# A change to a kernel

A Trainium2 kernel in raw Bass. Each change is traced through the code before it is run; then its result is given, and at the end why.

## The inputs

From the reference program:

~~~python
D_MODEL = 1024
BATCH = 1
SEQ = 512
DEPTH = 1
DEC_BATCH = 8
DEC_SEQ = 1
PAST_LEN = 2048
PAGE_SIZE = 128
D_RNN = 1280
RNN_BLOCKS = 16
RNN_BW = D_RNN // RNN_BLOCKS
CONV_W = 4
LRU_C = 8.0
N_HEADS = 16
N_KV = 4
HEAD_DIM = 64
GROUP = N_HEADS // N_KV
WINDOW = 128
ROPE_THETA = 10000.0
Q_W = N_HEADS * HEAD_DIM
KV_W = N_KV * HEAD_DIM
PEER_HEADS = 8
N_KEYS = 128
N_EXPERTS = N_KEYS * N_KEYS
PEER_DK = 256
PEER_DHALF = PEER_DK // 2
PEER_TOPK = 16
PEER_HK = PEER_HEADS * PEER_TOPK
PEER_CHUNK = 64
EPS = 1e-6
NEG = -1e30
IN_SPLITS = [D_RNN, 2 * D_RNN, 2 * D_RNN + Q_W, 2 * D_RNN + Q_W + KV_W,
             2 * D_RNN + Q_W + 2 * KV_W, 2 * D_RNN + Q_W + 2 * KV_W + D_MODEL]
D_IN = 2 * D_RNN + Q_W + 2 * KV_W + 2 * D_MODEL
kernel_name = "hybrid_rglru_swa_peer_decode_step"
~~~

The reference program's inputs, by name, type and shape:

~~~text
x_prompt: float32 [1, 512, 1024]
x_sample: float32 [8, 1, 1024]
state_conv: float32 [1, 8, 3, 1280]
state_rnn: float32 [1, 8, 1280]
cache_win_k: float32 [1, 8, 128, 4, 64]
cache_win_v: float32 [1, 8, 128, 4, 64]
c_prompt: float32 [1, 1024]
c_sample: float32 [8, 1024]
g_norm1: float32 [1, 1024]
g_norm2: float32 [1, 1024]
g_final: float32 [1024]
w_mod: float32 [1, 1024, 6144]
b_mod: float32 [1, 6144]
w_in: float32 [1, 1024, 6144]
conv_w: float32 [1, 4, 1280]
conv_b: float32 [1, 1280]
w_a: float32 [1, 16, 80, 80]
b_a: float32 [1, 1280]
w_i: float32 [1, 16, 80, 80]
b_i: float32 [1, 1280]
lam: float32 [1, 1280]
w_rnn_out: float32 [1, 1280, 1024]
sinks: float32 [1, 16]
w_attn_out: float32 [1, 1024, 1024]
w_out: float32 [1, 1024, 1024]
w_pq: float32 [1, 1024, 2048]
sub_keys: float32 [1, 8, 2, 128, 128]
u_tab: float32 [1, 16384, 1024]
v_tab: float32 [1, 16384, 1024]
~~~

## The kernel

This version passes the check below. Parts that the changes do not touch are left out, as marked.

~~~python
from contextlib import ExitStack
import concourse.bass as bass
from concourse import mybir
F32 = mybir.dt.float32
F32R = mybir.dt.float32r
U32 = mybir.dt.uint32
BF16 = mybir.dt.bfloat16
ALU = mybir.AluOpType
ACT = mybir.ActivationFunctionType
AX = mybir.AxisListType
P = 128
D = 1024
# ... lines 13 to 25 left out
TILES = SEQ // P
# ... lines 27 to 29 left out
PH, NKEYS, TOPK = 8, 128, 16
# ... lines 31 to 33 left out
SLOT = 8
# ... lines 35 to 41 left out
for _name, _w in (("ident", P), ("ones", P), ("mask", 2 * P), ("cos", N), ("sin", N), ("iota", TOPK),
                  ("gsel", NKV), ("turn", P), ("sel16", P), ("selT", P), ("zeros", P)):
# ... lines 44 to 54 left out
CP = CT * P
W = CP + NB
TOK = (CP, W)
# ... lines 58 to 61 left out
for _name, _w in (("ident", P), ("ones", P), ("mask", 2 * P), ("iota", TOPK), ("gsel", NKV), ("turn", P), ("sel16", P),
# ... lines 63 to 72 left out
COST = []
# ... lines 74 to 78 left out
MODS = {"first": [("mod", 0), ("mod", 1)], "second": [("mod", 2), ("mod", 3)] + [("modT", i) for i in range(4)],
        ("xr", 2): [("mod", 4)], ("xr", 4): [("modT", 4)], ("xr", 6): [("mod", 5)], ("xr", 8): [("modT", 5)],
        ("v", CT - 1): [("mod", 6)], ("band", RC - 1): [("modT", 6), ("mod", 7)], ("turn", QK_THEN[-2]): [("modT", 7)],
        "scores": [("mod", 8)], ("o", 0): [("modT", 8), ("mod", 9)], ("o", 1): [("modT", 9)],
        "norm": [("mod", 10), ("mod", 11)], "rows": [("modT", 10), ("modT", 11)]}
def _plan():
    def product(ch, name, i=0, pieces=(), cost=0.0):
        NO[ch, name, i] = len(NO)
        COST.append(cost)
# ... lines 88 to 102 left out
    def chunk(ch):
# ... lines 104 to 112 left out
        for c in QK_FIRST:
            block(ch, "qk", c)
            if last is not None:
                product(ch, "turn", last, (), 0.45)
            last = c
        band(ch, 1)
        for c in QK_THEN:
            block(ch, "qk", c)
            product(ch, "turn", last, (), 0.45)
            mods(ch, ("turn", last))
            last = c
        product(ch, "turn", last, (), 0.45)
# ... lines 125 to 181 left out
SPLIT_NO = {p: n for n, p in enumerate(q for q in PIECES if q[0] == 0 and q[1] in ("gate_r", "gate_a", "attn", "out"))}
NSPLIT, NHI = len(SPLIT_NO), 3
# ... lines 184 to 186 left out
    slot, nth, after, last, count, place = {}, {}, {}, {}, {}, [0, 0]
# ... lines 188 to 200 left out
GROUPS = 2 * HEADS
PARTS = 4
SAMPLE_HEAD = HEADS - PH
SAMPLE_GROUP = 2 * SAMPLE_HEAD
ORDER = list(range(TILES - 1)) + [TILES, TILES - 1]
LAST_GROUP = [2 * PH * (t + 1) - 1 for t in range(TILES - 1)] + [SAMPLE_GROUP, GROUPS]
def _group(g):
    head, part = divmod(g, 2) if g <= SAMPLE_GROUP else (SAMPLE_HEAD + 1 + (g - SAMPLE_GROUP - 1) // 2, (g - SAMPLE_GROUP - 1) % 2)
    return head, part, next(o for o, last in enumerate(LAST_GROUP) if g <= last)
GROUP = [_group(g) for g in range(GROUPS + 1)]
FIRST_GROUP = [next(g for g, (head, _, _) in enumerate(GROUP) if head == h) for h in range(HEADS + 1)]
TURN_NO = [g if g < SAMPLE_GROUP else g - 1 for g in range(GROUPS + 1)]
RANK_FROM = [PARTS * g - 2 * PARTS + 2 * int(h in (1, 2)) for h, g in enumerate(FIRST_GROUP)]
STAGE_AT = [f + 1 if h in (1, 2, CT * PH) else f - 1 for h, f in enumerate(RANK_FROM)]
HALF_WAY = NO[1, "keys", 0] + 1
HALF_QUARTER = PARTS * (2 * PH * CT - 2)
LAST_QUARTER = HALF_QUARTER + 20
U_SLOTS = V_SLOTS = SLOT * (GROUPS + 1)
# ... lines 219 to 225 stand in the diff
    share = [4 + len(slots) for slots in V_AT]
    for (lo, hi), quarters in (((PEER_FROM, HALF_WAY), HALF_QUARTER), ((HALF_WAY, NPRODUCTS), LAST_QUARTER - HALF_QUARTER)):
        total, spent, at = sum(COST[lo:hi]), 0.0, lo
        begun = len(limits) // parts
        gathers = [share[begun + i // parts] for i in range(quarters * parts)]
        for i in range(quarters * parts):
            goal = total * sum(gathers[:i + 1]) / sum(gathers)
            while at < hi and spent + COST[at] / 2 <= goal:
                spent += COST[at]
                at += 1
            limits.append(at)
        limits[-1] = hi
    return limits
def _v_slots():
    quarters, done, k = [], 0, 0
    window = PARTS * 2 * PH * CT
    while done < V_SLOTS:
        early = V_FIRST * max(0, min(k, V_TURN) - V_LAG) + V_SECOND * max(0, min(k, window) - V_TURN)
        before = V_FIRST * (V_TURN - V_LAG) + V_SECOND * (window - V_TURN)
        late = (V_SLOTS - before) * max(0, k - window) / (U_QUARTERS + V_LAG + 1 - window)
        known = SLOT * ((k - V_LAG) // PARTS + 1) if k >= V_LAG else 0
        goal = min(int(early + late), known, V_SLOTS, done + 4)
        quarters.append(list(range(done, goal)))
        done = max(done, goal)
        k += 1
    return quarters
V_AT = _v_slots()
MIDDLE = _limits(2)[0::2]
LIMITS = _limits(2)[1::2]
# ... lines 255 to 261 stand in the diff
V_BEFORE = [max([e for e in range(g) if (e in IN_U_PLACE) == (g in IN_U_PLACE)], default=None) for g in range(GROUPS + 1)]
V_NTH = [sum(1 for e in range(g + 1) if (e in IN_U_PLACE) == (g in IN_U_PLACE)) for g in range(GROUPS + 1)]
BANK_FROM = -(-(LAST_QUARTER + 1 - DOTS_LAG) // PARTS)
BANK_OF = {CT: 1, CT + 1: 0, CT + 2: 1}
BANK_AT = {CT: LAST_QUARTER, CT + 1: LAST_QUARTER + 1, CT + 2: PARTS * (LAST_GROUP[CT] + 1) + DOTS_LAG + 1}
U_FILLS = [len(range(j, U_SLOTS, UPLACES)) for j in range(SLOT)]
U_LAST = [range(j, U_SLOTS, UPLACES)[-1] for j in range(SLOT)]
A_H = 0
A_XC = A_H + 2 * CW
# ... lines 271 to 279 left out
A_TURN = A_SPREAD + NTURN * SLOT * 32
# ... lines 281 to 283 left out
A_END = A_HOT + 2 * TOPK * TOPK
# ... lines 285 to 294 left out
def peer_program(nc, X, Wd, O):
    ctx = ExitStack()
    with ctx:
        def sb(name, shape, dt=F32):
            return ctx.enter_context(nc.sbuf_tensor(name, shape, dt))
        def sem(name):
            return ctx.enter_context(nc.semaphore(name))
        def rounded(name, at, n):
            with ExitStack() as place:
                if at:
                    place.enter_context(nc.sbuf_tensor(name + "_before", [P, at], F32))
                return place.enter_context(nc.sbuf_tensor(name, [P, n], F32R))[:, :].rearrange("p (k n) -> p k n", k=DC)
        h_hi, h_lo, o_hi, o_lo, m_hi, m_lo = [rounded(name, at, DC * CP) for name, at in (
            ("h_hi", A_HHI), ("h_lo", A_HLO), ("o_hi", A_OHI), ("o_lo", A_OLO), ("m_hi", A_MHI), ("m_lo", A_MLO))]
        w_hi = [rounded(f"w_hi{i}", at, D) for i, at in enumerate(A_HI)]
        w_lo = [rounded(f"w_lo{i}", at, D) for i, at in enumerate(
            [A_RING + s * SLOTW for s in range(OWN)] + [A_V + s * SLOTW for s in range(EXTRA)])]
        def packed(name, at, n):
            with ExitStack() as place:
                place.enter_context(nc.sbuf_tensor(name + "_before", [P, at], F32))
                return place.enter_context(nc.sbuf_tensor(name, [P, n], BF16))[:, :]
        onehot, keyx = packed("onehot", A_HOT, 2 * TOPK * TOPK), packed("keyx", A_HOT + TOPK * TOPK, 2 * TOPK * TOPK)
        arena = sb("arena", [P, A_END])
        const = sb("const", [P, NLOCAL])
        par = sb("par", [P, NPAR])
        mod = sb("mod", [P, 6 * DC, NCOND])
        small = sb("small", [P, DC * NCOND + NSTATE])
        v_row = sb("v_row", [P, 4, KVW])
        kprev = sb("kprev", [P, 2, P])
        stat = sb("stat", [P, 2, 5 * G])
# ... lines 325 to 331 stand in the diff
        acc += [ctx.enter_context(nc.psum_tensor(f"acc{i}", [P, 512], F32)) for i in range(1, NACC)]
        turned = ctx.enter_context(nc.psum_tensor("turned", [P, 512], F32))
        y = ctx.enter_context(nc.psum_tensor("y", [P, 2, 512], F32))
        x_rows = nc.dram_tensor("x_rows", (TILES + 1, P, D), F32, kind="Internal").ap()
        key_rows = nc.dram_tensor("key_rows", (TILES, P, 2 * D), F32, kind="Internal").ap()
        key_srows = nc.dram_tensor("key_srows", (NB, 2 * D), F32, kind="Internal").ap()
        def area(a, n, c=None):
            v = arena[:, a:a + n]
            return v if c is None else v.rearrange("p (c n) -> p c n", c=c)
# ... lines 341 to 343 left out
        def prm(name, c=None):
            a, w = PAR_COLS[name]
            return par[:, a:a + w] if c is None else par[:, a:a + w].rearrange("p (c n) -> p c n", c=c)
# ... lines 347 to 358 left out
        ring = [area(at, SLOTW) for at in [A_RING + s * SLOTW for s in range(OWN)] + [A_V + s * SLOTW for s in range(EXTRA)]]
# ... lines 360 to 395 left out
        spread = [area(A_SPREAD + i * SLOT * 32, SLOT * 32) for i in range(NTURN)]
        apart = [area(A_TURN + i * 2 * P, 2 * P) for i in range(2)]
        to_rows = area(A_TURN + 512, SLOT * 32)
        column, sixteenth, to_gather = area(A_TURN + 768, 32), area(A_TURN + 800, 16), area(A_TURN + 816, SLOT)
        stage = [area(A_STAGE + a * 2 * NKEYS, 2 * NKEYS) for a in range(2)]
        cand = area(A_CAND, TOPK * TOPK)
        best = pk[:, 64:96].rearrange("p (s k) -> p s k", s=2)
        fv, fexp = pk[:, 96:112], pk[:, 112:128]
        gs = [pk[:, 144 + 16 * a:160 + 16 * a] for a in range(3)]
        nfv, fsum, frec = pk[:, 288:289], pk[:, 289:290], pk[:, 290:291]
        dots = [pk[:, 8 * q:8 * q + 8] for q in range(2)]
        gl = pk[:, 16:24]
        fstat = pk[:, 24:28]
        w_s = pk[:, 32:40]
        known = pk[:, 296:296 + 2 * SLOT * NWEIGHTS].rearrange("p (g t k) -> p g t k", g=NWEIGHTS, t=2)
        wcol = [known[:, i, 1, :] for i in range(NWEIGHTS)]
# ... lines 412 to 418 stand in the diff
        s_ready = sem("s_ready")
        s_free = [sem(f"s_free{i}") for i in range(NACC)]
        s_d, s_a = sem("s_d"), sem("s_a")
        s_sig0, s_cond = sem("s_sig0"), sem("s_cond")
        s_h = sem("s_h")
        s_sq = sem("s_sq")
        s_hi, s_lo, s_hhi, s_hlo, s_ohi, s_olo = [sem(n) for n in ("s_hi", "s_lo", "s_hhi", "s_hlo", "s_ohi", "s_olo")]
        s_tap, s_cv, s_conv = sem("s_tap"), sem("s_cv"), sem("s_conv")
        s_elam, s_lam = sem("s_elam"), sem("s_lam")
        s_tanh, s_decay, s_var, s_root = sem("s_tanh"), sem("s_decay"), sem("s_var"), sem("s_root")
        s_gates, s_state = sem("s_gates"), sem("s_state")
        s_kz, s_rot, s_keyz = sem("s_kz"), sem("s_rot"), sem("s_keyz")
        s_hg = sem("s_hg")
        s_sm, s_exp, s_prob = sem("s_sm"), sem("s_exp"), sem("s_prob")
        s_sv, s_smax, s_sa, s_o = sem("s_sv"), sem("s_smax"), sem("s_sa"), sem("s_o")
        s_stale = sem("s_stale")
        s_mg, s_x1 = sem("s_mg"), sem("s_x1")
        s_sp = [sem(f"s_sp{i}") for i in range(NSPILL)]
        s_st = sem("s_st")
        s_stage = [sem(f"s_stage{i}") for i in range(2)]
        s_top, s_fv, s_fexp, s_idx, s_gs = sem("s_top"), sem("s_fv"), sem("s_fexp"), sem("s_idx"), sem("s_gs")
        s_keyi, s_keyx, s_nfv, s_names = sem("s_keyi"), sem("s_keyx"), sem("s_nfv"), sem("s_names")
        s_sw, s_stores = sem("s_sw"), sem("s_stores")
        s_sidx, s_idxread = sem("s_sidx"), sem("s_idxread")
        s_u = [sem(f"s_u{j}") for j in range(UPLACES)]
        s_vt = [sem(f"s_vt{j}") for j in range(SLOT)]
# ... lines 445 to 450 stand in the diff
        s_yfree, s_x2, s_rms, s_fin, s_store = sem("s_yfree"), sem("s_x2"), sem("s_rms"), sem("s_fin"), sem("s_store")
        s_passed = sem("s_passed")
        def await_product(eng, ch, name, i=0):
            n = NO[ch, name, i]
            eng.wait_ge(s_ready, n + 1)
            return acc[n % NACC]
        def release(ins, ch, name, i=0):
            ins.then_inc(s_free[NO[ch, name, i] % NACC], 1)
# ... lines 459 to 477 left out
            for pair in range(PH // 2):
                for t in range(CT + ch):
                    SPILL_NO[ch, "keys", (CT + ch) * pair + t] = len(SPILL_NO)
        A_SPILLS = sum(1 for key in SPILL_NO if key[0] == 0)
        class Course:
            def __init__(self, steps):
                self.steps = steps
                self.at = -1
# ... lines 486 to 491 stand in the diff
            return (2 * head + part) % NWEIGHTS, TURN_NO[old[0]] + 1 if old else 0
        block = ctx.enter_context(nc.Block())
        @block.sync
        def _(sp):
            order = list(PIECES)
            loaded = [0]
            stored = [0]
            def load(p):
# ... lines 500 to 503 left out
                if name in ("band", "rnn"):
                    src = Wd[name][i]
                elif name == "v":
                    src = Wd[name][0][:, i * D:(i + 1) * D]
                elif name == "keys":
                    src = Wd[name][i // 2][:, i % 2 * 512:i % 2 * 512 + 512]
                else:
                    src = Wd[name][i // 2][:, i % 2 * D:(i % 2 + 1) * D]
                sp.dma_start(ring[s][:, 0:PIECE_COLS.get(name, D)], src).then_inc(s_w[s], 16)
# ... lines 513 to 528 left out
            def dense():
                sp.dma_start(small[:, 0:DC * NCOND], X["cT"]).then_inc(s_c, 16)
                load_until((0, "mod", 3))
                sp.dma_start(xT[:, :, 0:CP], X["xT"].rearrange("p (c n) -> p c n", c=DC)[:, :, 0:CP]).then_inc(s_x, 16)
                sp.dma_start(par[:, :], X["par"]).then_inc(s_par, 16)
                a, b = CONST_COLS["ident"][0], LOCAL_COLS["ident"][0]
                sp.dma_start(const[:, b:b + 2 * P], X["const"][:, a:a + 2 * P]).then_inc(s_const, 16)
                load_until((0, "mod", 15))
                a, b = CONST_COLS["mask"][0], LOCAL_COLS["mask"][0]
                sp.dma_start(const[:, b:b + 2 * P], X["const"][:, a:a + 2 * P]).then_inc(s_const2, 16)
                a, b, w = CONST_COLS["iota"][0], LOCAL_COLS["iota"][0], TOPK + NKV + 3 * P
                sp.dma_start(const[:, b:b + w], X["const"][:, a:a + w]).then_inc(s_const2, 16)
                sp.dma_start(states[:, RC * 3:RC * 27], X["conv_state"]).then_inc(s_conv0, 16)
                for name in ("cos", "sin"):
                    a, b = CONST_COLS[name][0], LOCAL_COLS[name][0]
                    sp.dma_start(const[:, b:b + CP], X["const"][:, a:a + CP]).then_inc(s_cs, 16)
                for ch in range(2):
                    yield from load_while(NO[ch, "s", 0])
                    if ch == 0:
                        sp.dma_start(O["win_k"], X["keep_k"]).then_inc(s_st, 16)
                        sp.dma_start(O["win_v"], X["keep_v"]).then_inc(s_st, 16)
                    else:
# ... lines 551 to 562 left out
                        sp.dma_start(area(A_CACHE, 2048), X["caches"][:, 0:2048]).then_inc(s_kc, 16)
# ... lines 564 to 566 left out
                        sp.dma_start(area(A_CACHE, 2048), X["caches"][:, 2048:4096]).then_inc(s_vc, 16)
# ... lines 568 to 570 left out
                    n, at = TOK[ch], ch * CP
                    sp.dma_start(x1[:, :, 0:n], X["xT"].rearrange("p (c n) -> p c n", c=DC)[:, :, at:at + n]).then_inc(s_xres, 16)
                    yield from load_while(NO[ch, "out", DC - 1] + 1)
                    if ch == 0:
                        yield NO[ch, "out", DC - 1]
                        await_product(sp, ch, "out", DC - 1)
                        sp.dma_start(xT, X["xT"].rearrange("p (c n) -> p c n", c=DC)[:, :, CP:N]).then_inc(s_x, 16)
                        sp.wait_ge(s_rot, RC)
                        for name in ("cos", "sin"):
                            a, b = CONST_COLS[name][0], LOCAL_COLS[name][0]
                            sp.dma_start(const[:, b:b + W], X["const"][:, a + CP:a + N]).then_inc(s_cs, 16)
# ... lines 582 to 624 left out
            def store_tile(tile):
                sp.wait_ge(s_fin, ORDER.index(tile) + 1)
# ... lines 627 to 632 left out
            for k in range(QUARTERS + 8):
                if k == 4:
                    sp.dma_start(gfin, X["gfin"]).then_inc(s_gfin, 16)
                if k < len(LIMITS):
                    course.until(LIMITS[k])
                if k in STAGE_AT[1:]:
                    load_stage(STAGE_AT.index(k, 1))
                if k == RANK_FROM[SAMPLE_HEAD] + 5:
                    sp.wait_ge(s_idx, SAMPLE_HEAD + 1)
                    for e in range(2):
                        sp.dma_start(eidx_s[e:P:2, :], eidx[SAMPLE_HEAD % NINDEX][0:PH * NB, SLOT * e:SLOT * e + SLOT]).then_inc(s_sidx, 16)
# ... lines 644 to 660 left out
        def _(pe):
# ... lines 662 to 710 left out
            def sum_early(k):
                pe.wait_ge(s_sq, DC + k + 1)
                return pe.matmul(turned[:, 0:CP], ones, squares2[:, k, 0:CP], start=(k == 0), stop=(k == DC - 1), skip_group_check=True)
# ... lines 714 to 727 left out
            def turned_rows(ch, c):
                a, n = take(ch, "turn", c), TOK[ch]
# ... lines 730 to 732 left out
                pe.matmul(a[:, 0:n], cst("turn"), qk[:, c, 0:n], start=True, stop=True).then_inc(s_ready, 1)
# ... lines 734 to 804 left out
            def token_rows(ch, name, src):
                for i in range(2 * (CT + ch)):
# ... lines 807 to 810 left out
                    for k in range(4):
                        mm = pe.transpose(a[0:rows, k * P:(k + 1) * P], src[:, 4 * h + k, t * P:t * P + rows], ident)
# ... lines 813 to 834 left out
            def chunk(ch):
# ... lines 836 to 847 left out
                for c in QK_FIRST:
                    yield NO[ch, "qk", c]
                    project(ch, "qk", c, hT)
                    if last is not None:
# ... lines 852 to 854 left out
                for c in QK_THEN:
# ... lines 856 to 858 left out
                    yield from modulations(ch, ("turn", last))
                    last = c
                yield NO[ch, "turn", last]
# ... lines 862 to 959 left out
                for h in range(2):
# ... lines 961 to 964 left out
                    for k in range(4):
# ... lines 966 to 968 left out
                        else:
                            mm = pe.matmul(a[:, k * P:(k + 1) * P], gain[:, 0:1].to_broadcast([P, P]), ident, start=True, stop=True)
                    mm.then_inc(s_ready, 1)
            def dense():
                pe.wait_ge(s_cond, 2)
                yield from modulations(0, "first")
                yield NO[0, "norm", 0]
                first_norm(0)
# ... lines 977 to 992 stand in the diff
                pe.wait_ge(s_spread, g + 1)
                if first and o:
                    pe.wait_ge(s_yfree, o)
                rows_v, landed = (u_row, s_u) if g in IN_U_PLACE else (vt_row, s_vt)
                for j in range(QUAD * a, QUAD * a + QUAD):
                    pe.wait_ge(landed[j], 16 * (V_NTH[g] + (U_FILLS[j] if g in IN_U_PLACE else 0)))
                for h in range(2):
                    for q in range(QUAD):
                        j = QUAD * a + q
                        rows = slice(32 * q, 32 * q + 32) if g != SAMPLE_GROUP else slice(0, 32)
                        mm = pe.matmul(y[rows, h, :], spread[g % NTURN][:, 32 * j:32 * j + 32], rows_v[j][:, h * 512:(h + 1) * 512],
                                       start=first and (g != SAMPLE_GROUP or q == 0), stop=True, skip_group_check=True)
                mm.then_inc(s_vrd, 1)
            course = Course(dense())
            course.until(PEER_FROM)
            for k in range(QUARTERS):
                if k < len(LIMITS):
                    course.until(MIDDLE[k])
                if SUMS_LAG <= k < len(V_AT) + SUMS_LAG:
                    for s in V_AT[k - SUMS_LAG]:
                        if s % QUAD == QUAD - 1:
# ... lines 1014 to 1021 stand in the diff
            def link(ins):
                mine[0] += 1
                ins.then_inc(s_a, 1)
                act.wait_ge(s_a, mine[0])
            eps = prm("eps")
            def take(ch, name, i=0):
                return await_product(act, ch, name, i)
            def modulations(ch, place):
                for what, i in MODS.get(place, ()) if ch == 0 else ():
                    if what == "mod":
                        yield NO[0, "mod", i]
                        a = take(0, "mod", i)
                        release(act.copy(mrow[i], a[:, 0:P]), 0, "mod", i)
# ... lines 1035 to 1039 left out
            def round_piece(n):
                p = next(q for q in SPLIT_NO if SPLIT_NO[q] == n)
                src = await_piece(act, p)
                if n >= NHI:
                    before = next(q for q in SPLIT_NO if SPLIT_NO[q] == n - NHI)
                    await_product(act, *before)
                act.copy(w_hi[n % NHI], src[:, 0:D].rearrange("p (k n) -> p k n", k=DC)).then_inc(s_hi, 1)
            def root(ch, which):
                n = TOK[ch]
                a = take(ch, "norm", which)
                if ch == 0 and which:
                    a = turned
# ... lines 1052 to 1073 left out
            def query(ch, c):
                a, n = take(ch, "qk", c), TOK[ch]
                release(act.copy(qk[:, c, 0:n], a[:, 0:n]), ch, "qk", c)
# ... lines 1077 to 1083 left out
            def att_copies(ch, i):
                if i >= 2:
                    await_product(act, ch, "o", i - 2)
                for kb in range(0 if ch or i >= NKV else 1, 2):
                    yield NO[ch, "t", 2 * i + kb]
                    a = take(ch, "t", 2 * i + kb)
                    release(act.copy(probsT[i % 2][:, kb, :], a[:, :]), ch, "t", 2 * i + kb)
# ... lines 1091 to 1103 left out
            def sample_stage(n):
# ... lines 1105 to 1112 left out
                elif n == 2:
                    release(act.copy(sp_pT, a[:, 0:P]), 1, "sample", 2)
            def spill_rows(ch, name, i, rows=P):
# ... lines 1116 to 1119 left out
                release(act.copy(spill[k % NSPILL][0:rows, :], a[0:rows, :]), ch, name, i)
            def chunk(ch):
                n = TOK[ch]
                cw, cb = prm("convw", CONV), prm("convb")
                for c in range(RC):
# ... lines 1125 to 1130 left out
                    link(act.copy(xwin[c % 3][:, 0:3], st_conv[:, c, :]))
                    release(act.copy(xwin[c % 3][:, 3:3 + n], a[:, 0:n]), ch, "xr", c)
# ... lines 1133 to 1136 left out
                for t in range(CT + ch):
                    yield NO[ch, "v", t]
                    a, rows = take(ch, "v", t), rows_of(t)
                    release(act.copy(v_row[0:rows, v_slot(ch, t), :], a[0:rows, 0:KVW]), ch, "v", t)
# ... lines 1141 to 1144 left out
                else:
                    act.wait_ge(s_h, DC)
                    for k in range(DC):
                        act.copy(h_hi[:, k, :], hT[:, k, 0:CP]).then_inc(s_hhi, 1)
# ... lines 1149 to 1159 left out
                for i, c in enumerate(QK_THEN):
# ... lines 1161 to 1164 left out
                    yield from modulations(ch, ("turn", last))
# ... lines 1166 to 1185 left out
                for c in range(DC):
                    yield NO[ch, "gate_r", c]
                    merge_gate(ch, "gate_r", c)
                    if ch == 0:
                        round_piece(c + NHI)
                        if c == 2:
                            act.wait_ge(s_o, 1)
                            for k in range(DC):
                                act.copy(o_hi[:, k, :], qk[:, k, 0:CP]).then_inc(s_ohi, 1)
# ... lines 1195 to 1226 left out
                for pair in range(PH // 2):
                    for c in range(4 * pair, 4 * pair + 4):
                        yield NO[ch, "pq", c]
                        a = take(ch, "pq", c)
                        release(act.copy(pq[c // PH][:, c % PH, 0:n], a[:, 0:n]), ch, "pq", c)
                        if ch == 0 and c == 1:
                            yield NO[0, "first", 0]
                            a = take(0, "first", 0)
                            release(act.copy(stage[0], a[:, 0:2 * NKEYS]), 0, "first", 0)
# ... lines 1236 to 1239 left out
                    for i in range(0 if pair else 2 * (CT + ch)):
# ... lines 1241 to 1244 left out
                        release(act.copy(dst, a[0:rows_of(t), :]), ch, "rowsh", i)
                    if pair == 1:
                        if ch:
                            for h in range(2):
                                yield NO[ch, "spread", h]
                                a = take(ch, "spread", h)
                                release(act.copy(h_samples[:, h * 512:(h + 1) * 512], a[:, :]), ch, "spread", h)
# ... lines 1252 to 1269 left out
            def spread_keys(head):
                act.wait_ge(s_keyi, head + 1)
                if head:
                    act.wait_ge(s_names, head)
                to = keyx.rearrange("p (s i n) -> p s i n", s=2, i=TOPK)
                act.activation(to[:, 0], keyi[:, 0:16].unsqueeze(2).to_broadcast([P, TOPK, TOPK]), ACT.Copy, scale=float(NKEYS))
                act.copy(to[:, 1], keyi[:, 16:32].unsqueeze(2).to_broadcast([P, TOPK, TOPK])).then_inc(s_keyx, 1)
# ... lines 1277 to 1283 left out
            def number(head):
                act.wait_ge(s_names, head + 1)
                if head - NINDEX == SAMPLE_HEAD:
                    act.wait_ge(s_sidx, 16 * 2)
                elif head >= NINDEX:
                    act.wait_ge(s_idxread, head - NINDEX + int(head - NINDEX < SAMPLE_HEAD))
                at = fresh(FIRST_GROUP[head])[0]
                act.copy(eidx[head % NINDEX].rearrange("p (g k) -> p g k", g=2), known[:, at:at + 2, 0, :]).then_inc(s_idx, 1)
            def weights(g):
                head, part, _ = GROUP[g]
                if g != SAMPLE_GROUP:
# ... lines 1295 to 1302 left out
                at, over = fresh(g)
                if over:
                    act.wait_ge(s_apart, over)
                act.activation(gl, dots[g % 2], ACT.Gelu).then_inc(s_gl, 1)
                act.wait_ge(s_gl, g + 1)
                for j in range(SLOT):
                    ins = act.activation(wcol[at][:, j:j + 1], gl[:, j:j + 1], ACT.Copy, scale=gains[:, j:j + 1])
                ins.then_inc(s_wcol, 1)
            def turn(g):
                n = TURN_NO[g]
                if g >= NTURN:
                    act.wait_ge(s_vrd, 2 * (g - NTURN + 1))
                if g == SAMPLE_GROUP:
                    act.wait_ge(s_wcol, g + 1)
                    for j in range(SLOT):
                        ins = act.activation(spread[g % NTURN][:, 32 * j:32 * j + 32], cst("selT")[:, 0:32], ACT.Copy,
# ... lines 1319 to 1329 stand in the diff
                else:
                    for b in range(1 + 2 * BANK_OF[o], 3 + 2 * BANK_OF[o]):
                        act.wait_ge(s_free[b], len(range(b, NPRODUCTS, NACC)))
                act.copy(h_banks[BANK_OF[o]][:, :, :], h_of[o].rearrange("p (h n) -> p h n", h=2)).then_inc(s_bank, 1)
            def take_sums(o):
                tile = ORDER[o]
                if o == TILES:
                    act.activation(fstat[:, 3:4], eps, ACT.Sqrt)
# ... lines 1338 to 1343 left out
                act.copy(dst[0:rows, :].rearrange("p (h n) -> p h n", h=2), y[0:rows, :, :]).then_inc(s_yfree, 1)
            def root_mean_square(o):
                tile = ORDER[o]
                rows = P if tile < TILES else NB
                src, junk = (ysum, xin) if tile < TILES else (hcur[1], xin_s)
                act.wait_ge(s_x2, o + 1)
                act.activation(junk[0:rows, :], src[0:rows, :], ACT.Square, accum_out=fstat[0:rows, 0:1]).then_inc(s_rms, 1)
# ... lines 1351 to 1355 left out
            exponentials(0)
            number(0)
            for k in range(QUARTERS):
                for o in BANK_AT:
                    if k == BANK_AT[o]:
                        bank_rows(o)
                if k in TILE_AT:
                    take_sums(TILE_AT.index(k))
# ... lines 1364 to 1369 stand in the diff
                    spread_keys(RANK_FROM.index(k - 3, 1))
                if k - 5 in RANK_FROM[1:]:
                    number(RANK_FROM.index(k - 5, 1))
                    exponentials(RANK_FROM.index(k - 5, 1))
                if k - 2 in TILE_AT:
                    root_mean_square(TILE_AT.index(k - 2))
                if k < len(LIMITS):
                    course.until(LIMITS[k])
# ... lines 1378 to 1380 left out
        def _(dve):
# ... lines 1382 to 1405 left out
            def modulations(ch, place):
                for what, i in MODS.get(place, ()) if ch == 0 else ():
                    if what == "modT":
                        yield NO[0, "modT", i]
                        a = await_product(dve, 0, "modT", i)
                        release(dve.tensor_tensor(mod[:, 4 * i:4 * i + 4, :], a[:, 0:P].rearrange("p (c n) -> p c n", c=4)[:, :, 0:NCOND],
                                                  bmod[:, 4 * i:4 * i + 4].unsqueeze(2).to_broadcast([P, 4, NCOND]), ALU.add), 0, "modT", i)
            def scale_rows(ch, which, dst, src, r):
# ... lines 1414 to 1416 left out
                for c in range(DC):
                    ins = dve.tensor_tensor(dst[:, c, 0:n], src[:, c, 0:n], r[:, 0:n], ALU.mult)
                link(ins)
            def gains(shift, g):
                gain = mod[:, shift + DC:shift + 2 * DC, :]
                link(dve.scalar_tensor_tensor(gain, gain, 1.0, g.unsqueeze(2).to_broadcast([P, DC, NCOND]), ALU.add, ALU.mult))
            def modulate(ch, shift, rows, to):
                gain = mod[:, shift + DC:shift + 2 * DC, :]
                if ch:
                    link(dve.tensor_tensor(rows[:, :, CP:W], rows[:, :, CP:W], gain[:, :, 1:NCOND], ALU.mult))
                    link(dve.tensor_tensor(rows[:, :, CP:W], rows[:, :, CP:W], mod[:, shift:shift + DC, 1:NCOND], ALU.add))
                    if to is not rows:
                        dve.tensor_copy(to[:, :, CP:W], rows[:, :, CP:W])
                for c in range(DC):
                    dve.tensor_scalar(to[:, c, 0:CP], rows[:, c, 0:CP], gain[:, c, 0:1], mod[:, shift + c, 0:1],
# ... lines 1432 to 1443 left out
            def sample_conv():
                cw, cb = prm("convw", CONV), prm("convb")
                out = xc[:, :, CP:W]
                def tap(k):
                    return cw[:, k, :].unsqueeze(2).to_broadcast([P, RC, NB])
                dve.wait_ge(s_conv0, 16)
                link(dve.tensor_tensor(out, newx, tap(CONV - 1), ALU.mult))
                link(dve.tensor_tensor(out, out, cb.unsqueeze(2).to_broadcast([P, RC, NB]), ALU.add))
# ... lines 1452 to 1481 left out
            def rotate(ch, c):
                n = TOK[ch]
                a = await_product(dve, ch, "turn", c)
                dve.tensor_tensor(a[:, 0:n], a[:, 0:n], cst("sin")[:, 0:n], ALU.mult)
                link(dve.tensor_tensor(qk[:, c, 0:n], qk[:, c, 0:n], cst("cos")[:, 0:n], ALU.mult))
                release(dve.tensor_tensor(qk[:, c, 0:n], qk[:, c, 0:n], a[:, 0:n], ALU.add), ch, "turn", c)
                await_read(dve, ch, "turn", c)
# ... lines 1489 to 1520 left out
            def att_normalise(ch, i):
# ... lines 1522 to 1525 left out
                dve.tensor_tensor(probs[i % 2], probs[i % 2], st[:, 3 * G:4 * G].unsqueeze(2).to_broadcast([P, G, 2 * P]),
# ... lines 1527 to 1538 left out
            def sample_queries():
# ... lines 1540 to 1546 left out
                for kk in range(2):
                    ins = dve.tensor_tensor(sp_prod.rearrange("p (b k h) -> p b k h", b=NB, k=2)[:, :, kk, :],
                                            sp_q.rearrange("p (b k h) -> p b k h", b=NB, k=2)[:, :, kk, :],
                                            qk[:, 2 * G + kk, CP:W].unsqueeze(2).to_broadcast([P, NB, 2 * G]), ALU.mult)
                ins.then_inc(s_sv, 1)
            def sample_stage(n):
                a = await_product(dve, 1, "sample", n)
                if n == 1:
                    await_read(dve, 1, "sample", 0)
                    link(dve.tensor_copy(sp_s[:, 0:P], a[:, 0:P]))
                    release(dve.tensor_tensor(sp_vm.rearrange("p (g d) -> p g d", g=NKV), a[:, 256:512].rearrange("p (g d) -> p g d", g=NKV),
                                              cst("gsel").unsqueeze(2).to_broadcast([P, NKV, HD]), ALU.mult), 1, "sample", 1)
                    await_read(dve, 1, "sample", 1)
                    dve.tensor_reduce(sp_v, sp_vm.rearrange("p (g d) -> p d g", g=NKV), AX.X, ALU.add)
                    link(dve.tensor_reduce(sp_st[:, 0:1], sp_s, AX.X, ALU.max))
# ... lines 1562 to 1613 left out
            def chunk(ch):
# ... lines 1615 to 1635 left out
                for c in QK_FIRST[:-1]:
                    yield NO[ch, "turn", c]
# ... lines 1638 to 1642 left out
                yield NO[ch, "turn", QK_FIRST[-1]]
# ... lines 1644 to 1646 left out
                yield NO[ch, "turn", QK_THEN[0]]
                rotate(ch, QK_THEN[0])
                scans(ch, 1, (7, 8))
                yield NO[ch, "turn", QK_THEN[1]]
# ... lines 1651 to 1656 left out
                for c in QK_THEN[2:-1]:
                    yield NO[ch, "turn", c]
                    rotate(ch, c)
                    yield from modulations(ch, ("turn", c))
                yield NO[ch, "turn", QK_THEN[-1]]
# ... lines 1662 to 1748 left out
            def dot_products(g, js):
                o = GROUP[g][2]
                if js[0] == 0:
                    if g >= 2:
                        dve.wait_ge(s_wcol, g - 1)
                    if g == 0 or GROUP[g - 1][2] != o:
# ... lines 1755 to 1760 left out
                for j in js:
                    nth, place = divmod(SLOT * g + j, UPLACES)
                    row, h = u_row[place], h_of[o]
                    if g >= BANK_FROM:
                        dve.wait_ge(s_bank, o - CT + 1)
                        row, h = row.rearrange("p (h n) -> p h n", h=2), h_banks[BANK_OF[o]][:, :, :]
                    dve.wait_ge(s_u[place], 16 * (nth + 1))
                    dve.tensor_tensor_reduce(row, row, h, 1.0, 0.0, ALU.mult, ALU.add,
# ... lines 1769 to 1792 left out
            def best_sums():
                rank(dve.tensor_tensor(cand.rearrange("p (i j) -> p i j", i=TOPK), best[:, 0, :].unsqueeze(2).to_broadcast([P, TOPK, TOPK]),
                                       best[:, 1, :].unsqueeze(1).to_broadcast([P, TOPK, TOPK]), ALU.add))
# ... lines 1796 to 1804 left out
            def experts(head):
                dve.wait_ge(s_fv, head + 1)
                dve.tensor_scalar(pos2[:, 0:16], posi, 4, None, ALU.logical_shift_right)
                rank(dve.tensor_scalar(pos2[:, 16:32], posi, TOPK - 1, None, ALU.bitwise_and))
                rank(dve.tensor_copy(places.rearrange("p s n -> p (s n)"), pos2))
                rank(dve.tensor_tensor(onehot.rearrange("p (s i n) -> p s i n", s=2, i=TOPK), counts.unsqueeze(1).to_broadcast([P, 2, TOPK, TOPK]),
                                       places.unsqueeze(2).to_broadcast([P, 2, TOPK, TOPK]), ALU.is_equal))
                dve.wait_ge(s_keyx, head + 1)
                rank(dve.tensor_tensor(onehot, onehot, keyx, ALU.mult))
                at, over = fresh(FIRST_GROUP[head])
                if over:
                    dve.wait_ge(s_apart, over + 1)
                if head:
                    dve.wait_ge(s_idx, head)
                dve.tensor_reduce(known[:, at:at + 2, 0, :], onehot.rearrange("p (m g k) -> p g k m", g=2, k=SLOT), AX.X, ALU.add).then_inc(s_names, 1)
            def sieves():
                dve.wait_ge(s_const, 16)
                dve.wait_ge(s_const2, 32)
                link(dve.tensor_copy(counts, cst("iota").unsqueeze(2).to_broadcast([P, TOPK, TOPK])))
                link(dve.tensor_reduce(sixteenth, ident.rearrange("p (a s) -> p s a", s=16), AX.X, ALU.add))
                link(dve.tensor_reduce(to_gather.rearrange("p (a q) -> p a q", a=2), ident.rearrange("p (q a s) -> p a q s", q=QUAD, a=2), AX.X, ALU.add))
# ... lines 1826 to 1839 stand in the diff
                if head - 3 == SAMPLE_HEAD:
                    dve.wait_ge(s_sw, 16 * 2)
                elif head >= 3:
                    dve.wait_ge(s_wcol, FIRST_GROUP[head - 2])
                dve.tensor_scalar(gs[head % 3], fexp, frec, None, ALU.mult).then_inc(s_gs, 1)
                dve.wait_ge(s_gs, head + 1)
            def add_residual(o):
                tile = ORDER[o]
# ... lines 1848 to 1877 left out
            for k in range(QUARTERS):
                if DOTS_LAG <= k < U_QUARTERS + DOTS_LAG:
                    g, q = divmod(k - DOTS_LAG, PARTS)
                    dot_products(g, (2 * q,))
                    if k < len(LIMITS):
                        course.until(MIDDLE[k])
                    dot_products(g, (2 * q + 1,))
                if k - 2 in RANK_FROM[1:]:
                    best_keys(RANK_FROM.index(k - 2, 1))
                if k - 3 in RANK_FROM[1:]:
                    best_sums()
                if k - 4 in RANK_FROM[1:]:
# ... lines 1890 to 1895 stand in the diff
                    add_residual(TILE_AT.index(k - 1))
                if k - 3 in TILE_AT:
                    final_norm(TILE_AT.index(k - 3))
                if k < len(LIMITS):
                    course.until(LIMITS[k])
            if TILE_AT[TILES] + 1 >= QUARTERS:
                add_residual(TILES)
            if TILE_AT[TILES] + 3 >= QUARTERS:
                final_norm(TILES)
        @block.gpsimd
        def _(pool):
            def settled():
                pool.sem_inc(s_passed, 1)
            def gather(row, table, idx, signal, more):
                settled()
                pool.indirect_dma_start(out=row, out_offset=None, in_=table,
                                        in_offset=bass.IndirectOffsetOnAxis(ap=idx, axis=0), **more).then_inc(signal, 16)
            def gather_u(g, j):
                head, part, _ = GROUP[g]
                if j == 0:
                    if g == SAMPLE_GROUP:
# ... lines 1917 to 1922 left out
                idx = eidx[head % NINDEX][:, part * SLOT + j:part * SLOT + j + 1] if g != SAMPLE_GROUP else eidx_s[:, j:j + 1]
                gather(u_row[n % UPLACES], X["u_tab"], idx, s_u[n % UPLACES], {"engine_sem": s_idxread} if part and j == SLOT - 1 else {})
            def gather_v(g, j):
                row, signal = (u_row[j], s_u[j]) if g in IN_U_PLACE else (vt_row[j], s_vt[j])
                if g == 0:
                    pool.wait_ge(s_ready, EXTRA_OVER)
                elif V_BEFORE[g] is None:
                    pool.wait_ge(s_urd, U_LAST[j] + 1)
                else:
                    pool.wait_ge(s_vrd, 2 * V_BEFORE[g] + j // QUAD + 1)
                if g == SAMPLE_GROUP:
                    gather(row, X["v_tab"], eidx_s[:, j:j + 1], signal, {})
# ... lines 1935 to 1941 stand in the diff
            def dense():
                yield NO[0, "qk", 9]
                clear_keys(0)
                for k in range(DC):
                    pool.wait_ge(s_hhi, k + 1)
                    pool.tensor_tensor(h_lo[:, k, :], hT[:, k, 0:CP], h_hi[:, k, :].bitcast(F32), ALU.subtract).then_inc(s_hlo, 1)
                for k in range(DC):
                    pool.wait_ge(s_ohi, k + 1)
# ... lines 1950 to 1964 left out
def kernel(**inputs):
# ... lines 1966 to 1990 left out
    weights = {
# ... lines 1992 to 2027 left out
    fix("iota", np.arange(TOPK)[None, :])
    turn = np.zeros((P, P))
    turn[p ^ HH, p] = np.where(p % HD < HH, -1.0, 1.0)
    fix("turn", turn)
# ... lines 2032 to 2039 left out
    arrays = {
# ... lines 2041 to 2046 left out
        "gfin": np.tile(z["g_final"], (P, 1)), "u_tab": one["u_tab"], "v_tab": one["v_tab"],
# ... lines 2048 to 2051 left out
    sent, X, Wd, O = {}, {}, {}, {}
    for group, made in ((arrays, X), (weights, Wd)):
        for name, a in group.items():
            a = np.ascontiguousarray(a)
            tag = ("in_" if made is X else "w_") + name
            sent[tag] = a
            made[name] = nc.dram_tensor(tag, a.shape, mybir.dt.from_np(a.dtype), kind="ExternalInput").ap()
    for name, shape in outs.items():
        O[name] = nc.dram_tensor(f"out_{name}", shape, F32, kind="ExternalOutput").ap()
    peer_program(nc, X, Wd, O)
# ... lines 2062 to 2075 left out
~~~

## The check

Each version is built for the chip and then run in the instruction-level simulator with its race detector on. The run must end, and the outputs must be finite and agree with the reference within bounds. A version can fail by a data race, a semaphore race, a deadlock, NaN or inf, wrong values, a read of memory that it has not written, or a refusal by the build. The simulator fills memory that was never written with NaN and refuses most reads of bytes that still belong to an earlier tile.

## Change 1, to the kernel above

~~~diff
--- before.py
+++ after.py
@@ -219,7 +219,7 @@
 U_QUARTERS = U_SLOTS // 2
 QUAD = 4
 V_FIRST, V_SECOND, V_LAG, V_TURN = 2.0, 1.0, 10, 68
-DOTS_LAG, TURN_LEAD, SUMS_LAG = 2, 3, 2
+DOTS_LAG, NAMES_LEAD, TURN_LEAD, SUMS_LAG = 2, 6, 2, 2
 WEIGHTS_LAG = PARTS + DOTS_LAG
 def _limits(parts):
     limits = []
@@ -255,7 +255,7 @@
 QUARTERS = len(V_AT) + SUMS_LAG + 1
 TILE_AT = [next(k for k, slots in enumerate(V_AT) if SLOT * last + SLOT - 1 in slots) + SUMS_LAG for last in LAST_GROUP]
 V_FROM = [next(k for k, slots in enumerate(V_AT) if SLOT * g in slots) for g in range(GROUPS + 1)]
-NWEIGHTS, NINDEX, NTURN = 26, 3, 3
+NWEIGHTS, NINDEX, NTURN, NNAMES = 26, 3, 3, 4
 assert all(g + NWEIGHTS > (V_FROM[g] + 4) // PARTS + 2 for g in range(GROUPS))
 assert all(V_FROM[g] - TURN_LEAD > PARTS * g + WEIGHTS_LAG for g in range(GROUPS))
 IN_U_PLACE = [g for g in range(SAMPLE_GROUP + 1, GROUPS + 1) if V_FROM[g] > U_QUARTERS and (GROUPS - g) % 2 == 0]
@@ -325,7 +325,7 @@
         counts = sb("counts", [P, TOPK * TOPK], BF16)[:, :].rearrange("p (i n) -> p i n", i=TOPK)
         places = sb("places", [P, 2 * TOPK], BF16)[:, :].rearrange("p (s n) -> p s n", s=2)
         pk = sb("pk", [P, 296 + 2 * SLOT * NWEIGHTS])
-        pku = sb("pku", [P, 88 + TOPK * NINDEX + SLOT * NTURN], U32)
+        pku = sb("pku", [P, 88 + TOPK * NINDEX + SLOT * NNAMES], U32)
         acc = [ctx.enter_context(nc.psum_tensor("acc0", [P, 512], F32))]
         with ExitStack() as place:
             h_banks = [place.enter_context(nc.psum_tensor(f"h_bank{i}", [P, 2, 512], F32)) for i in range(2)]
@@ -412,7 +412,7 @@
         keyi, posi, pos2 = pku[:, 0:32], pku[:, 32:48], pku[:, 48:80]
         eidx_s = pku[:, 80:88]
         eidx = [pku[:, 88 + TOPK * a:88 + TOPK * (a + 1)] for a in range(NINDEX)]
-        vidx = [pku[:, 88 + TOPK * NINDEX + SLOT * a:88 + TOPK * NINDEX + SLOT * (a + 1)] for a in range(NTURN)]
+        vidx = [pku[:, 88 + TOPK * NINDEX + SLOT * a:88 + TOPK * NINDEX + SLOT * (a + 1)] for a in range(NNAMES)]
         s_c, s_par, s_x, s_const, s_const2, s_conv0 = [sem(n) for n in ("s_c", "s_par", "s_x", "s_const", "s_const2", "s_conv0")]
         s_cs, s_xres, s_kc, s_vc = sem("s_cs"), sem("s_xres"), sem("s_kc"), sem("s_vc")
         s_w = [sem(f"s_w{i}") for i in range(OWN + EXTRA)]
@@ -445,6 +445,7 @@
         s_urd, s_vrd = sem("s_urd"), sem("s_vrd")
         s_bank = sem("s_bank")
         s_gl, s_wcol = sem("s_gl"), sem("s_wcol")
+        s_split, s_named = sem("s_split"), sem("s_named")
         s_mask, s_apart, s_turned, s_vidx, s_spread, s_vidxread = [sem(n) for n in ("s_mask", "s_apart", "s_turned", "s_vidx", "s_spread", "s_vidxread")]
         s_gfin = sem("s_gfin")
         s_xin, s_xins = sem("s_xin"), sem("s_xins")
@@ -486,6 +487,12 @@
             def until(self, limit):
                 while self.at < limit:
                     self.at = next(self.steps, NPRODUCTS)
+        def turns_at(k):
+            found = []
+            for lead in (NAMES_LEAD, TURN_LEAD):
+                at = k + lead - 2
+                found.append(V_FROM.index(at) if at in V_FROM and at != V_FROM[SAMPLE_GROUP] else None)
+            return found
         def fresh(g):
             head, part, _ = GROUP[g]
             old = [e for e in range(g) if 2 * GROUP[e][0] + GROUP[e][1] == 2 * head + part - NWEIGHTS]
@@ -977,16 +984,28 @@
                 yield from modulations(0, "second")
                 for ch in range(2):
                     yield from chunk(ch)
-            def turn(g):
-                n = TURN_NO[g]
-                pe.wait_ge(s_apart, n + 1)
-                if n == 0:
+            def turns(k):
+                named, weighted = turns_at(k + 1)
+                if named is None and weighted is None:
+                    return
+                before = [t for t in (turns_at(e) for e in range(k + 1))]
+                names = [t[0] for t in before if t[0] is not None]
+                weights = [t[1] for t in before if t[1] is not None]
+                if not names:
                     pe.wait_ge(s_mask, 1)
                     await_read(pe, 0, "norm", 1)
                 else:
-                    pe.wait_ge(s_spread, SAMPLE_GROUP if g == SAMPLE_GROUP + 1 else g)
-                pe.matmul(turned[:, 0:SLOT * 32], apart[n % 2][:, P:2 * P], to_rows, start=True, stop=True)
-                pe.matmul(turned[:, 256:256 + SLOT], apart[n % 2][:, 0:P], to_gather, start=True, stop=True).then_inc(s_turned, 1)
+                    pe.wait_ge(s_vidx, len(names))
+                if weights:
+                    pe.wait_ge(s_spread, weights[-1] + 1)
+                if named is not None:
+                    n = TURN_NO[named]
+                    pe.wait_ge(s_split, n + 1)
+                    pe.matmul(turned[:, 256:256 + SLOT], apart[n % 2][:, 0:P], to_gather, start=True, stop=True).then_inc(s_named, 1)
+                if weighted is not None:
+                    n = TURN_NO[weighted]
+                    pe.wait_ge(s_apart, n + 1)
+                    pe.matmul(turned[:, 0:SLOT * 32], apart[n % 2][:, P:2 * P], to_rows, start=True, stop=True).then_inc(s_turned, 1)
             def expert_sums(g, a):
                 o = GROUP[g][2]
                 first = a == 0 and (g == 0 or GROUP[g - 1][2] != o)
@@ -1014,8 +1033,7 @@
                             expert_sums(s // SLOT, s % SLOT // QUAD)
                 if k < len(LIMITS):
                     course.until(LIMITS[k])
-                if k + TURN_LEAD - 1 in V_FROM and k + TURN_LEAD - 1 != V_FROM[SAMPLE_GROUP]:
-                    turn(V_FROM.index(k + TURN_LEAD - 1))
+                turns(k)
         @block.scalar
         def _(act):
             mine = [0]
@@ -1319,11 +1337,12 @@
                                              scale=wcol[fresh(g)[0]][:, j:j + 1])
                     ins.then_inc(s_spread, 1)
                     return
-                if n >= NTURN:
-                    act.wait_ge(s_vidxread, n - NTURN + 1)
-                act.wait_ge(s_turned, n + 1)
-                act.copy(vidx[n % NTURN], turned[:, 256:256 + SLOT]).then_inc(s_vidx, 1)
                 act.copy(spread[g % NTURN], turned[:, 0:SLOT * 32]).then_inc(s_spread, 1)
+            def turn_names(g):
+                n = TURN_NO[g]
+                if n >= NNAMES:
+                    act.wait_ge(s_vidxread, n - NNAMES + 1)
+                act.copy(vidx[n % NNAMES], turned[:, 256:256 + SLOT]).then_inc(s_vidx, 1)
             def bank_rows(o):
                 if o == CT + 2:
                     act.wait_ge(s_urd, SLOT * (LAST_GROUP[CT] + 1))
@@ -1364,6 +1383,13 @@
                 g, late = divmod(k - WEIGHTS_LAG, PARTS)
                 if late == 0 and 0 <= g <= GROUPS:
                     weights(g)
+                named, weighted = turns_at(k)
+                if named is not None:
+                    act.wait_ge(s_named, TURN_NO[named] + 1)
+                if weighted is not None:
+                    act.wait_ge(s_turned, TURN_NO[weighted] + 1)
+                if named is not None:
+                    turn_names(named)
                 if k + TURN_LEAD - 2 in V_FROM:
                     turn(V_FROM.index(k + TURN_LEAD - 2))
                 if k - 3 in RANK_FROM[1:]:
@@ -1826,14 +1852,21 @@
                 link(dve.tensor_reduce(column, ident.rearrange("p (q c) -> p c q", q=QUAD), AX.X, ALU.add))
                 dve.tensor_tensor(to_rows.rearrange("p (j c) -> p j c", j=SLOT), to_gather.unsqueeze(2).to_broadcast([P, SLOT, 32]),
                                   column.unsqueeze(1).to_broadcast([P, SLOT, 32]), ALU.mult).then_inc(s_mask, 1)
+            def spread_out(to, src):
+                return dve.tensor_tensor(to.rearrange("p (s k) -> p s k", s=16), src.unsqueeze(1).to_broadcast([P, 16, SLOT]),
+                                         sixteenth.unsqueeze(2).to_broadcast([P, 16, SLOT]), ALU.mult)
             def turn(g):
                 n = TURN_NO[g]
                 dve.wait_ge(s_wcol, g + 1)
                 if n >= 2:
                     dve.wait_ge(s_turned, n - 1)
-                dve.tensor_tensor(apart[n % 2].rearrange("p (t s k) -> p t s k", t=2, s=16),
-                                  known[:, fresh(g)[0], :, :].unsqueeze(2).to_broadcast([P, 2, 16, SLOT]),
-                                  sixteenth.unsqueeze(1).unsqueeze(3).to_broadcast([P, 2, 16, SLOT]), ALU.mult).then_inc(s_apart, 1)
+                spread_out(apart[n % 2][:, P:2 * P], known[:, fresh(g)[0], 1, :]).then_inc(s_apart, 1)
+            def turn_names(g):
+                n = TURN_NO[g]
+                dve.wait_ge(s_names, GROUP[g][0] + 1)
+                if n >= 2:
+                    dve.wait_ge(s_named, n - 1)
+                spread_out(apart[n % 2][:, 0:P], known[:, fresh(g)[0], 0, :]).then_inc(s_split, 1)
             def shares(head):
                 dve.wait_ge(s_fexp, head + 1)
                 rank(dve.reciprocal(frec, fsum))
@@ -1890,6 +1923,8 @@
                     experts(RANK_FROM.index(k - 4, 1))
                 if k - 6 in RANK_FROM[1:]:
                     shares(RANK_FROM.index(k - 6, 1))
+                if k + NAMES_LEAD in V_FROM and k + NAMES_LEAD != V_FROM[SAMPLE_GROUP]:
+                    turn_names(V_FROM.index(k + NAMES_LEAD))
                 if k + TURN_LEAD in V_FROM and k + TURN_LEAD != V_FROM[SAMPLE_GROUP]:
                     turn(V_FROM.index(k + TURN_LEAD))
                 if k - 1 in TILE_AT:
@@ -1935,7 +1970,7 @@
                     return
                 n = TURN_NO[g]
                 pool.wait_ge(s_vidx, n + 1)
-                gather(row, X["v_tab"], vidx[n % NTURN][:, j:j + 1], signal, {"engine_sem": s_vidxread} if j == SLOT - 1 else {})
+                gather(row, X["v_tab"], vidx[n % NNAMES][:, j:j + 1], signal, {"engine_sem": s_vidxread} if j == SLOT - 1 else {})
             def clear_keys(ch):
                 pool.wait_ge(s_conv, ch + 1)
                 pool.memset(area(A_P, NKV * 3 * P), 0.0).then_inc(s_kz, 1)
~~~

### Trace

1. Hunks, in order.
 - Constants: `NAMES_LEAD` = 6 is new, and `TURN_LEAD` goes from 3 to 2.
 - `NNAMES` = 4 sizes the `vidx` ring; `pku` grows by 8 U32 per partition.
 - New semaphores `s_split` and `s_named`; new helper `turns_at`.
 - PE: `turn(g)` becomes `turns(k)`, with separate matmuls into `turned[:, 256:264]` and `turned[:, 0:256]`.
 - ACT: `turn_names` is split from `turn`, and the waits move to the loop.
 - DVE: `turn` writes only `apart[...][:, P:2*P]`; `turn_names` writes `[:, 0:P]`.
 - Pool: the `vidx` index is taken modulo 4.

2. Schedule numbers. The listed constants are consistent with TILES 4, CT 2, GROUPS 64 and SAMPLE_GROUP 48, so V_SLOTS = 520 and U_QUARTERS = 260. In `_v_slots`, the first goal above 0 is at k=11 (2*(11-10)=2), so V_FROM[0]=11. Up to k=68 the rate is 2 slots a quarter, a group every 4 quarters; then 1 slot, every 8; after 128 it is 344/143=2.41, about every 3.3. Slot 176 (group 22) starts near k=129. V_FROM[62]=262, V_FROM[63]=265, V_FROM[64]=269. A quarter adds at most 4 slots, so the values of V_FROM are distinct and `index` is unambiguous.

3. Do the three engines agree on quarters? For names, DVE acts at V-6. PE calls `turns_at(k+1)`, where at = k+5, so it acts at V-5. ACT has at = k+4, so V-4. For weights the quarters are V-2, V-1 and V. ACT's call `turn(V_FROM.index(k + TURN_LEAD - 2))` is at k=V, the same quarter as its `s_turned` wait. Group 0 gives names at 5, 6, 7 and weights at 9, 10, 11. Group 64 gives 263, 264, 265 and 267, 268, 269, all inside QUARTERS. All three skip the sample group except ACT's `turn`, whose sample branch returns without touching `turned`. The counts match.

4. Are the names ready at V-6? DVE `turn_names` waits for `s_names` at head+1. `experts(head)` runs at RANK_FROM+4, that is 4g-4 (4g-2 for heads 1 and 2), on the same queue. The assert gives V-2 > 4g+6, so V-6 > 4g+2. At the end, V_FROM[64]-6=263 against experts at 4*63-4=248. ACT's unconditional `number(0)` before its loop needs head 0's names, which points to `experts(0)` in the DVE prelude; that call is left out. The wait is satisfied from earlier program order.

5. Are the weights ready at V-2? `s_wcol` g+1 comes from ACT quarter 4g+6. Group 0: 9 > 6. Group 63: 263 > 258. Group 64, outside the assert's range: 267 > 262. No cycle.

6. Can `known` be overwritten before both reads? `experts` still waits for `s_apart` at over+1. Each `s_apart` increment is now on the weight half, and the name half of the same group was issued four quarters earlier on VectorE, whose queue the Trainium skill calls strict FIFO. The wait lies between the final reads and the overwrite. Could it block DVE on itself, since `s_apart` comes a quarter later? Old group 21 has its partner 22 turned near 127, while the rewrite 26 groups later is near 4*47-4=184. That is far ahead.

7. `apart` reuse. Name half: DVE waits `s_named` n-1, so the matmul of n-2 is complete. Weight half: `s_turned` n-1, likewise. PE reads after `s_split` n+1 or `s_apart` n+1, so each half has its own producer count. Old layout `(t s k)`: t=0 is columns 0 to 127 with names and t=1 is 128 to 255 with weights; the new slices with `known[..., 0, :]` and `known[..., 1, :]` match. Both operands broadcast to [P,16,8] and `(s k)` covers 128 columns. Both inputs lie in SBUF and start at partition 0.

8. PSUM bank `turned`. Could PE write while ACT reads? Before any matmul PE waits `s_vidx` at len(names) and `s_spread` at weights[-1]+1. `before` covers e=0..k, which are exactly the events of PE quarters up to k-1. At PE k=10 the names of group 1 (V=15) and weights of group 0 (V=11) coincide: names=[0], so the wait is `s_vidx` 1, weights is empty, and both matmuls issue. ACT at k=11 waits `s_named` 2 and `s_turned` 1 before either copy, so its first read follows both writes. With only one event, the other's earlier copy is already awaited. After the sample, weights[-1]=47 gives `s_spread` 48 for group 49's weights; ACT's sample copy does not read `turned`, so 48 suffices.

9. Does one `start=True` spoil the other's values? The Trainium skill's PSUM page says `first_mm` clears bits over the bank, not data. Neither group accumulates with a second matmul, so both column ranges keep their values.

10. The removed PE wait included `s_mask` and `await_read(pe, 0, "norm", 1)`. The first event is now names of group 0 at k=6, and `if not names` is true there, so both still precede the first write. `to_gather` is linked before the `s_mask` instruction. PE has run `course.until(PEER_FROM)` earlier, past the chunk 0 norm, so this cannot wait on its own later work.

11. `vidx` ring. ACT waits `s_vidxread` n-3, the last gather of n-4, before rewriting slot n%4. At n=63 (g=64, quarter 265) it needs group 60's slot 487, gathered near 258. At n=4, quarter V_FROM[4]-4=23, it needs slot 7 of group 0, near 14. Pool reads after `s_vidx` n+1, now four quarters early. The sample group uses `eidx_s` and no `s_vidxread`, which TURN_NO reflects. The U32 space is 88+48+32=168 columns, with the last slot at 160:168; all in bounds.

12. `spread` ring. ACT `turn` at V keeps the `s_vrd` 2*(g-2) wait for group g-3, whose sums end by V_FROM[g-2]+2, at least four quarters before V late in the run. PE reads group g at V+2 after `s_spread` g+1, and its `turns` waits only for ACT quarters up to k, while ACT quarter k waits PE quarter k-1. These waits point backwards; no cycle appears.

13. Could DVE's earlier first write to `apart` (quarter 5 instead of 8) hit a dense buffer? The arena offsets around `A_TURN` are left out. The area carries `to_rows`, `column` and `sixteenth` beside it, set up with the masks, so nothing printed shows an overlap.

14. No fault was found. The riskiest new access is PE writing `turned` while ACT may be reading the bank; `pe.wait_ge(s_vidx, len(names))` with the `s_spread` wait, and ACT's paired waits before its first copy, close it. The remaining risk is the left-out arena map and DVE prelude. The forecast is a pass.

Verdict before the run: it passes the check (chance of passing: 88 in 100).

### Result

The version passed the check. It also gave the right result on a Trainium2 chip.

## Why change 1 passed

A near version failed with a data race:

~~~text
PsumBankConflict: PSUM bank conflict (core 0): Activation READ(turned) and the earlier PE WRITE(turned) both use PSUM bank 5, partitions 0-31, and nothing orders them: the earlier instruction is PE instruction #1787 and engine Activation is only synchronized with PE instructions through #1786.
Prior Instruction I-3012 :  PE Matmult wait:S[s_apart]>=1 out=[dt.float32@turned_set:[[512, 128], [1, 256]]] in=[dt.float32@arena_set+46896:[[48240, 128], [1, 256]], dt.float32@arena_set+46512:[[48240, 128], [1, 128]]] start_tensor_calc=True stop_tensor_calc=True tile_size=(128, 128) tile_position=(0, 0)  update:S[s_turned]++1
[cut]
~~~

From that version to this one:

~~~diff
--- before.py
+++ after.py
@@ -488,4 +488,10 @@
                 while self.at < limit:
                     self.at = next(self.steps, NPRODUCTS)
+        def turns_at(k):
+            found = []
+            for lead in (NAMES_LEAD, TURN_LEAD):
+                at = k + lead - 2
+                found.append(V_FROM.index(at) if at in V_FROM and at != V_FROM[SAMPLE_GROUP] else None)
+            return found
         def fresh(g):
             head, part, _ = GROUP[g]
@@ -979,19 +985,26 @@
                 for ch in range(2):
                     yield from chunk(ch)
-            def turn_names(g):
-                n = TURN_NO[g]
-                pe.wait_ge(s_split, n + 1)
-                if n == 0:
+            def turns(k):
+                named, weighted = turns_at(k + 1)
+                if named is None and weighted is None:
+                    return
+                before = [t for t in (turns_at(e) for e in range(k + 1))]
+                names = [t[0] for t in before if t[0] is not None]
+                weights = [t[1] for t in before if t[1] is not None]
+                if not names:
                     pe.wait_ge(s_mask, 1)
                     await_read(pe, 0, "norm", 1)
                 else:
-                    pe.wait_ge(s_vidx, n)
-                pe.matmul(turned[:, 256:256 + SLOT], apart[n % 2][:, 0:P], to_gather, start=True, stop=True).then_inc(s_named, 1)
-            def turn(g):
-                n = TURN_NO[g]
-                pe.wait_ge(s_apart, n + 1)
-                if n:
-                    pe.wait_ge(s_spread, SAMPLE_GROUP if g == SAMPLE_GROUP + 1 else g)
-                pe.matmul(turned[:, 0:SLOT * 32], apart[n % 2][:, P:2 * P], to_rows, start=True, stop=True).then_inc(s_turned, 1)
+                    pe.wait_ge(s_vidx, len(names))
+                if weights:
+                    pe.wait_ge(s_spread, weights[-1] + 1)
+                if named is not None:
+                    n = TURN_NO[named]
+                    pe.wait_ge(s_split, n + 1)
+                    pe.matmul(turned[:, 256:256 + SLOT], apart[n % 2][:, 0:P], to_gather, start=True, stop=True).then_inc(s_named, 1)
+                if weighted is not None:
+                    n = TURN_NO[weighted]
+                    pe.wait_ge(s_apart, n + 1)
+                    pe.matmul(turned[:, 0:SLOT * 32], apart[n % 2][:, P:2 * P], to_rows, start=True, stop=True).then_inc(s_turned, 1)
             def expert_sums(g, a):
                 o = GROUP[g][2]
@@ -1021,8 +1034,5 @@
                 if k < len(LIMITS):
                     course.until(LIMITS[k])
-                if k + NAMES_LEAD - 1 in V_FROM and k + NAMES_LEAD - 1 != V_FROM[SAMPLE_GROUP]:
-                    turn_names(V_FROM.index(k + NAMES_LEAD - 1))
-                if k + TURN_LEAD - 1 in V_FROM and k + TURN_LEAD - 1 != V_FROM[SAMPLE_GROUP]:
-                    turn(V_FROM.index(k + TURN_LEAD - 1))
+                turns(k)
         @block.scalar
         def _(act):
@@ -1328,5 +1338,4 @@
                     ins.then_inc(s_spread, 1)
                     return
-                act.wait_ge(s_turned, n + 1)
                 act.copy(spread[g % NTURN], turned[:, 0:SLOT * 32]).then_inc(s_spread, 1)
             def turn_names(g):
@@ -1334,5 +1343,4 @@
                 if n >= NNAMES:
                     act.wait_ge(s_vidxread, n - NNAMES + 1)
-                act.wait_ge(s_named, n + 1)
                 act.copy(vidx[n % NNAMES], turned[:, 256:256 + SLOT]).then_inc(s_vidx, 1)
             def bank_rows(o):
@@ -1376,6 +1384,11 @@
                 if late == 0 and 0 <= g <= GROUPS:
                     weights(g)
-                if k + NAMES_LEAD - 2 in V_FROM and k + NAMES_LEAD - 2 != V_FROM[SAMPLE_GROUP]:
-                    turn_names(V_FROM.index(k + NAMES_LEAD - 2))
+                named, weighted = turns_at(k)
+                if named is not None:
+                    act.wait_ge(s_named, TURN_NO[named] + 1)
+                if weighted is not None:
+                    act.wait_ge(s_turned, TURN_NO[weighted] + 1)
+                if named is not None:
+                    turn_names(named)
                 if k + TURN_LEAD - 2 in V_FROM:
                     turn(V_FROM.index(k + TURN_LEAD - 2))
~~~

The easiest place to break is bank sharing: names use `turned[:, 256:264]`, weights `turned[:, 0:256]`, in one PSUM bank. The PSUM skill page forbids PE writing while ACT reads one bank and quadrant, even at disjoint columns; the message enforces this.

At PE quarter 10, `turns_at(11)` gives names of group 1 (V_FROM 15) and weights of group 0 (V_FROM 11), so both matmuls issue. In the near version ACT's `turn_names` waited only `act.wait_ge(s_named, n + 1)`, then copied to `vidx`. That wait does not cover the weights matmul behind it. The message fits exactly: the PE Matmult with `wait:S[s_apart]>=1` and a 256-column output is #1787, while ACT is synchronized only through #1786, likely the names matmul before it (its id is not printed).

Here ACT takes `act.wait_ge(s_turned, TURN_NO[weighted] + 1)` before `turn_names(named)`, so its first read follows both writes. In the other direction, PE's waits `s_vidx` at `len(names)` and `s_spread` at `weights[-1] + 1` cover every earlier copy before the first matmul. The kernel before the change was protected by one `s_turned`, on the second of two adjacent matmuls, waited before both copies.

The trace in hindsight. The forecast was right. Step 8 decided it: the collision at quarter 10 and ACT's paired waits are precisely where the near version failed.

Step 6 is false in "Old group 21 has its partner 22" and "near 4*47-4=184". Group 21 belongs to head 10 with group 20; their slots are rewritten by `experts(23)`, whose first group is 46, at quarter 4*46-4 = 180. Group 21 has V_FROM 121, so its turn is at 119, and the closure stands.

Step 12 is one quarter early in "PE reads group g at V+2". `expert_sums` is called at a slot with `s % QUAD == QUAD - 1`, and no quarter holds more than three slots, so the fourth slot of a group comes after quarter V and the first read is at V+3 or later. That only widens the margin.

Step 4 leaned on a left-out prelude for head 0, and step 13 on the left-out arena map. The pass shows no fault in either in the simulated run.

To carry over. When one signalled pair of matmuls into a shared PSUM bank is split into separately signalled ones, list the iterations in which both issue, and check that the reader waits for both writes before its first read and that the writer waits for every earlier read of that bank.
